# A change to a kernel

A Trainium2 kernel in Tile. Each change is traced through the code before it is run; then its result is given, and at the end why.

## The inputs

From the reference program:

~~~python
D_MODEL = 1024
BATCH = 1
SEQ = 2048
DEPTH = 1
DEC_BATCH = 8
DEC_SEQ = 8
PAST_LEN = 16384
PAGE_SIZE = 128
D_PLE = 256
CONF_WIDTH = D_MODEL // 2
CONF_K = 31
DN_HEADS = 4
DN_HEAD_DIM = 128
DN_WIDTH = DN_HEADS * DN_HEAD_DIM
DN_CONV_K = 4
MIX_WIDTH = CONF_WIDTH + DN_WIDTH
IN_COLS = 2 * CONF_WIDTH + 4 * DN_WIDTH + 2 * DN_HEADS
D_FF = 2816
FFN_CONV_K = 3
CHUNK = 64
EPS = 1e-6
kernel_name = 'hybrid_conformer_gdn_step'
_drawn_inputs = setup_inputs
def setup_inputs(seed: int = 0) -> dict:
    key = jax.random.key(seed)
    ks = jax.random.split(key, 32)
    nrm = lambda k, shape, s=1.0: jax.random.normal(k, shape, jnp.float32) * s
    gain = lambda k, shape: 1.0 + 0.02 * jax.random.normal(k, shape, jnp.float32)
    dt = jnp.exp(jax.random.uniform(ks[20], (DEPTH, DN_HEADS), jnp.float32, np.log(1e-3), np.log(1e-1)))
    return {
        'x_prompt': nrm(ks[0], (BATCH, SEQ, D_MODEL)),
        'x_sample': nrm(ks[1], (DEC_BATCH, DEC_SEQ, D_MODEL)),
        'p_prompt': nrm(ks[2], (DEPTH, BATCH, SEQ, D_PLE)),
        'p_sample': nrm(ks[3], (DEPTH, DEC_BATCH, DEC_SEQ, D_PLE)),
        'state_conf_buf': nrm(ks[4], (DEPTH, DEC_BATCH, CONF_K - 1, CONF_WIDTH), 0.5),
        'state_dn_conv_buf': nrm(ks[5], (DEPTH, DEC_BATCH, DN_CONV_K - 1, 3 * DN_WIDTH)),
        'state_dn_S': nrm(ks[6], (DEPTH, DEC_BATCH, DN_HEADS, DN_HEAD_DIM, DN_HEAD_DIM)),
        'state_ffn_buf': nrm(ks[7], (DEPTH, DEC_BATCH, FFN_CONV_K - 1, 2 * D_FF)),
        'norm_mix_g': gain(ks[8], (DEPTH, D_MODEL)),
        'w_in': nrm(ks[9], (DEPTH, D_MODEL, IN_COLS), D_MODEL ** -0.5),
        'conf_dw_w': nrm(ks[10], (DEPTH, CONF_K, CONF_WIDTH), CONF_K ** -0.5),
        'conf_dw_b': nrm(ks[11], (DEPTH, CONF_WIDTH), 0.01),
        'conf_ln_g': gain(ks[12], (DEPTH, CONF_WIDTH)),
        'conf_ln_b': nrm(ks[13], (DEPTH, CONF_WIDTH), 0.02),
        'dn_conv_w': nrm(ks[14], (DEPTH, DN_CONV_K, 3 * DN_WIDTH), DN_CONV_K ** -0.5),
        'dn_a_log': jnp.log(jax.random.uniform(ks[15], (DEPTH, DN_HEADS), jnp.float32, 1.0, 16.0)),
        'dn_dt_bias': dt + jnp.log(-jnp.expm1(-dt)),
        'dn_norm_g': gain(ks[16], (DEPTH, DN_HEAD_DIM)),
        'w_out': nrm(ks[17], (DEPTH, MIX_WIDTH, D_MODEL), MIX_WIDTH ** -0.5),
        'norm_ffn_g': gain(ks[18], (DEPTH, D_MODEL)),
        'w_up': nrm(ks[19], (DEPTH, D_MODEL, 2 * D_FF), D_MODEL ** -0.5),
        'ffn_conv_w': nrm(ks[21], (DEPTH, FFN_CONV_K, 2 * D_FF), FFN_CONV_K ** -0.5),
        'ffn_conv_b': nrm(ks[22], (DEPTH, 2 * D_FF), 0.01),
        'w_down': nrm(ks[23], (DEPTH, D_FF, D_MODEL), D_FF ** -0.5),
        'w_ple': nrm(ks[24], (DEPTH, D_PLE, D_MODEL), D_PLE ** -0.5),
        'w_ple_gate': nrm(ks[25], (DEPTH, D_MODEL, D_MODEL), D_MODEL ** -0.5),
        'norm_final_g': gain(ks[26], (D_MODEL,)),
    }
def setup_inputs(seed=0):
    import zlib
    import numpy as np
    out = dict(_drawn_inputs(seed))
    spreads = {}
    factors = {'conf_dw_b': 7.29,
     'conf_ln_g': 6.374,
     'conf_ln_b': 7.336,
     'dn_norm_g': 7.175,
     'norm_ffn_g': 2.908,
     'ffn_conv_b': 8.0,
     'norm_final_g': 2.788}
    for name, (base, spread) in spreads.items():
        noise = np.random.default_rng([zlib.crc32(name.encode()), seed]).standard_normal(out[name].shape)
        drawn = base * np.exp(spread * noise) if base else spread * noise
        out[name] = __import__('jax').numpy.asarray(drawn.astype(out[name].dtype))
    for name, factor in factors.items():
        out[name] = (out[name] * factor).astype(out[name].dtype)
    return out
~~~

## The kernel

This version passes the check below. Parts that the changes do not touch are left out, as marked.

~~~python
from contextlib import ExitStack
import concourse.bass as bass
import concourse.tile as tile
from concourse import mybir
from concourse.masks import make_identity
from concourse._compat import with_exitstack
F32 = mybir.dt.float32
F32R = mybir.dt.float32r
I32 = mybir.dt.int32
AF = mybir.ActivationFunctionType
ALU = mybir.AluOpType
PSUM = bass.MemoryType.PSUM
DRAM = bass.MemoryType.DRAM
P = 128
D = 1024
KD = D // P
SEQ = 2048
NSQ = 8
LSQ = 8
NSAM = NSQ * LSQ
H = 4
CW = 512
FT = 22
# ... lines 24 to 26 left out
NTS = (2, 3, 3, 3, 3, 2)
NPASS = len(NTS)
NTM = max(NTS)
NMAX = max(n * P + (NSAM if i == NPASS - 1 else 0) for i, n in enumerate(NTS))
RSQ = 20
# ... lines 32 to 39 stand in the diff
    ctx: ExitStack,
    tc: tile.TileContext,
    x_prompt, x_sample, p_prompt, p_sample, st_conf, st_dn, st_S, st_ffn,
    norm_mix_g, w_in, conf_dw_w, conf_dw_b, conf_ln_g, conf_ln_b, dn_conv_w, dn_a_log, dn_dt_bias,
    dn_norm_g, w_out, norm_ffn_g, w_up, ffn_conv_w, ffn_conv_b, w_down, w_ple, w_ple_gate, norm_final_g,
    y_prompt, y_sample, o_conf_p, o_dn_p, o_S_p, o_ffn_p, o_conf_s, o_dn_s, o_S_s, o_ffn_s,
):
    nc = tc.nc
    V, A, G, T, SY = nc.vector, nc.scalar, nc.gpsimd, nc.tensor, nc.sync
    cpool = ctx.enter_context(tc.tile_pool(name="cpool", bufs=1))
    big = ctx.enter_context(tc.tile_pool(name="big", bufs=1))
    wp = ctx.enter_context(tc.tile_pool(name="wp", bufs=2))
    rp = ctx.enter_context(tc.tile_pool(name="rp", bufs=2))
    dp = ctx.enter_context(tc.tile_pool(name="dp", bufs=2))
    pg = ctx.enter_context(tc.tile_pool(name="pg", bufs=3, space=PSUM))
    pm = ctx.enter_context(tc.tile_pool(name="pm", bufs=2, space=PSUM))
    pd = ctx.enter_context(tc.tile_pool(name="pd", bufs=3, space=PSUM))
    dr = ctx.enter_context(tc.tile_pool(name="dr", bufs=2, space=DRAM))
    hw = ctx.enter_context(tc.tile_pool(name="hw", bufs=1, space=DRAM))
    uid = [0]
    def nm(s):
        uid[0] += 1
        return f"{s}_{uid[0]}"
    def const(shape, dt=F32, name="c"):
        return cpool.tile(shape, dt, tag=name, name=name)
    def bank():
        return pm.tile([P, 512], F32, tag="m", name=nm("m"))
    def dbank():
        return pd.tile([P, 512], F32, tag="d", name=nm("d"))
    def gbank():
        return pg.tile([P, 512], F32, tag="g", name=nm("g"))
    def bc(ap, n, axis):
        s = list(ap.shape)
        s.insert(axis, n)
        return ap.unsqueeze(axis).to_broadcast(s)
    def mm(out, lhsT, rhs, start, stop, skip=True):
        T.matmul(out, lhsT=lhsT, rhs=rhs, start=start, stop=stop, skip_group_check=skip)
    def trn(out, in_):
# ... lines 78 to 84 stand in the diff
        else:
            e.tensor_scalar(out=out, in0=in0, scalar1=s1, scalar2=s2, op0=op0, op1=op1)
    def tt(e, out, a, b, op):
        e.tensor_tensor(out=out, in0=a, in1=b, op=op)
    def act(out, in_, f=AF.Copy, **kw):
        A.activation(out, in_, f, **kw)
    MUL, ADD, SUB, MAX = ALU.mult, ALU.add, ALU.subtract, ALU.max
    ident = const([P, P], name="ident")
# ... lines 93 to 110 left out
    one1 = const([P, P], name="one1")
    V.memset(one1, 1.0)
    def xio(name, shape=(P, D)):
        return wp.tile(list(shape), F32, tag="xio", name=nm(name), bufs=3)
    def raw_tile(name, shape=(P, KD, P)):
        return wp.tile(list(shape), F32, tag="xio", name=nm(name), bufs=3)
    def t_tile(name="t"):
        return rp.tile([P, NMAX], F32, tag="t", name=nm(name), bufs=3)
    def r_tile(tag, w=NMAX, dt=F32):
        return rp.tile([P, w], dt, tag=tag, name=nm(tag), bufs=3)
    def srow_tile():
        return rp.tile([P, NSQ, 38], F32, tag="srow", name=nm("srow"), bufs=2)
    def h_tile(name="h"):
        return rp.tile([P, 512], F32, tag="h", name=nm(name), bufs=2)
    def pair(tag, bufs, dt=F32):
        return dp.tile([P, 2, P], dt, tag=tag, name=nm(tag), bufs=bufs)
    def load_T(name, rows, ncol, dst=None):
        R = sum(r.shape[0] for r in rows)
        nb = ncol // P
# ... lines 130 to 132 left out
        for c0 in range(0, ncol, D):
# ... lines 134 to 148 left out
    W = {}
# ... lines 150 to 167 left out
    cfh = const([P, 4, 30 + NSAM], name="cfh")
# ... lines 169 to 174 left out
    def staged(items, stages, stagger=1):
        st = [dict() for _ in items]
        out = []
        for tick in range((len(items) - 1) * stagger + len(stages)):
            for i, it in enumerate(items):
                k = tick - i * stagger
                if 0 <= k < len(stages):
                    out.append((tick, lambda f=stages[k], a=st[i], it=it: f(a, *it)))
        return out
    def run(thunks):
        for _, f in thunks:
            f()
    def split(src, hi, lo, hi_e="a", lo_e="g"):
        if hi_e == "a":
            act(hi, src)
# ... lines 190 to 196 stand in the diff
        w = w_tile()
        if key in halves:
            SY.dma_start(w.bitcast(F32), halves[key])
        else:
# ... lines 201 to 210 stand in the diff
        return ready.pop(0)
    def cols(w, c):
        return w.rearrange("(k p) c -> p k c", p=P)[:, :, c:c + P]
    def load_w(name, *at):
        key = (name, *at)
        if name == "ba":
            return ba_weights()
        if name == "down":
            nk = min(FG, FT - at[0])
            w = KD // nk * P
            rows = w_down[0, at[0] * P:(at[0] + nk) * P, :].rearrange("(k p) c -> p k c", p=P)
            return wblock(key, rows[:, :, at[1] * w:(at[1] + 1) * w], nk=nk)
        w = dict(w_in=w_in, w_out=w_out, w_up=w_up, w_gate=w_ple_gate)[name][0]
        return wblock(key, cols(w, at[0]), lo_e="v" if name in ("w_in", "w_out") and at[0] // P % 2 else "g")
    def gemm(ps, w, m, nk):
        whi, wlo = w
        mhi, mlo = m
        for k in range(nk):
# ... lines 229 to 237 stand in the diff
            k *= d
        t = dp.tile([P, RSQ if tag == "r" else 4], F32, tag=tag + "t", name=nm("rt"), bufs=2)[:p, :k]
        xh = dp.tile([P, RSQ if tag == "r" else 4], F32, tag=tag + "x", name=nm("rx"), bufs=2)[:p, :k]
        if len(x.shape) == 3:
            t, xh = (a.rearrange("p (i j) -> p i j", j=x.shape[2]) for a in (t, xh))
        ts(V, t.bitcast(I32), x.bitcast(I32), 1, ALU.arith_shift_right)
        ts(V, y.bitcast(I32), t.bitcast(I32), -1.0, MUL, float(0x5F3759DF), ADD)
        ts(V, xh, x, -0.5, MUL)
        for _ in range(3):
# ... lines 247 to 256 left out
    def token_rs(acc, q):
        ps = bank()
        for i, (t, c0, L) in enumerate(q.tiles):
            mm(ps[:L, t:t + 1], acc[:, c0:c0 + L], one1[:, 0:1], i == 0, i == len(q.tiles) - 1)
        v = dp.tile([P, 8], F32, tag="var", name=nm("var"), bufs=2)
        rs = dp.tile([P, 8], F32, tag="rsv", name=nm("rsv"), bufs=2)
# ... lines 263 to 274 left out
        for off, q0, ln in seg(q):
# ... lines 276 to 286 left out
    def make_pass(ip):
        q = Pass()
        q.ip = ip
        q.t0 = sum(NTS[:ip]) * P
        q.nt = NTS[ip]
        q.np = q.nt * P
        q.sam = ip == NPASS - 1
        q.n = q.np + (NSAM if q.sam else 0)
        q.tiles = [(t, t * P, P) for t in range(q.nt)] + ([(q.nt, q.np, NSAM)] if q.sam else [])
        return q
    def load_x(q, c0, L):
        xt = xio("xt")
        SY.dma_start(xt[:L], x_prompt[0, q.t0 + c0:q.t0 + c0 + L, :] if L == P else
# ... lines 300 to 308 stand in the diff
            for half in range(2):
                act(dbank()[:L], s["xt"][:L, half * 512:half * 512 + 512], AF.Square, accum_out=sx[:L, half:half + 1])
            v, rs = (dp.tile([P, 1], F32, tag="sy", name=nm("sy"), bufs=2) for _ in range(2))
            tt(V, v[:L], sx[:L, 0:1], sx[:L, 1:2], ADD)
            ts(V, v[:L], v[:L], 1.0 / D, MUL, EPS, ADD)
            rsqrt(rs[:L], v[:L])
            s["dg"] = dg = dp.tile([P, P], F32, tag="dg", name=nm("dg"), bufs=2)
            ts(V, dg[:L, :L], ident[:L, :L], rs[:L, 0:1], MUL)
        def turn(s, t, c0, L):
            xt = s["xt"]
            for half in range(2):
# ... lines 320 to 322 left out
                act(xt[:, half * 4 * L:(half + 1) * 4 * L], ps[:, :4 * L])
            SY.dma_start(q.xT[:, :, c0:c0 + L], xt[:, 0:KD * L].rearrange("p (b l) -> p b l", l=L))
        def bcast(s, t, c0, L):
            dg = s["dg"]
            ps = dbank()
            mm(ps[:, 0:L], one1[:L, :], dg[:L, :L], True, True)
            s["rb"] = dg[:, 0:L]
# ... lines 330 to 369 stand in the diff
                z.QKs = smb[:, 0:256].rearrange("p (h i) -> p h i", h=H)
                z.Ts = smb[:, 256:512].rearrange("p (h i) -> p h i", h=H)
            z.ssk, z.ssq, z.rk, z.irk = sm("ssk"), sm("ssq"), sm("rk"), sm("irk")
            G.memset(z.ssk, 1.0)
# ... lines 374 to 380 stand in the diff
            G.tensor_copy(row[:, 0:3], dnh[:, j, 0:3])
            if sam:
                G.tensor_copy(srow[:, :, 0:3], dnS[:, j, 4:28].rearrange("p (s r) -> p s r", r=3))
            ps = gbank()
            gemm_w(ps[:, :n], w, q.hT, 0, n)
            to_row(q, row, srow, 3, ps, lambda o, i, *a: act(o, i))
# ... lines 387 to 398 left out
        def dn_tail(j):
            if j < 8:
                y = z.qk[:, 4 + j if j < 4 else j - 4, :]
                ss = z.ssq if j < 4 else z.ssk
                ps = bank()
                sq = t_tile("sq")
                act(sq[:, :n], y[:, :n], AF.Square)
                for t, c0, L in tiles:
                    mm(ps[:L, t:t + 1], sq[:, c0:c0 + L], one1[:, 0:1], t == 0, t == len(tiles) - 1)
                V.tensor_copy(ss[:, 0:nt, j % 4], ps[:, 0:nt])
                if sam:
                    V.tensor_copy(ss[:NSAM, nt:nt + 1, j % 4], ps[:NSAM, nt:nt + 1])
            else:
                h, y = j - 8, z.y
                ps = bank()
                for t in range(nt):
                    trn(ps[:, t * P:(t + 1) * P], y[:, t * P:(t + 1) * P])
                tt(V, z.vtk[:, 0:nt, h * P:(h + 1) * P], ps[:, :nt * P].rearrange("p (t c) -> p t c", c=P),
                   bc(z.irk[:, 0:nt, h], P, 2), MUL)
                if sam:
                    ps = bank()
# ... lines 420 to 426 stand in the diff
            act(th[:, :n], ps[:, :n], AF.Tanh, scale=0.5)
# ... lines 428 to 437 stand in the diff
                for g in range(2):
                    SY.dma_start(st[:120, g], st_conf[0, 4 * g:4 * g + 4, :, b * P:(b + 1) * P].rearrange(
# ... lines 440 to 450 stand in the diff
            act(th[:, :n], pt[:, :n], AF.Tanh, scale=0.5)
            def put(o, i, off, ln):
                a = th[:, off:off + ln]
                stt(V, o, sv(a) if len(o.shape) == 3 else a, 1.0, i, ADD, MUL)
            to_row(q, row, srow, 30, z.pv, put)
            G.tensor_copy(cfh[:, b, 0:30], row[:, np_:np_ + 30])
            if sam:
                G.tensor_copy(sv(cfh[:, b, 30:30 + NSAM]), srow[:, :, 30:38])
        def conf_sam(b, t0):
            cfS, row, srow = W["cf"], z.rows[:, b, :], sr[b]
            ys = sv(row[:, 30 + np_:30 + n])
            win = raw_tile("win", (P, 4, NSQ, 31))
            for t in range(4):
                tt(V, win[:, t], srow[:, :, t0 + t:t0 + t + 31], bc(cfS[:, b, 0:31], NSQ, 1), MUL)
            V.tensor_reduce(out=ys[:, :, t0:t0 + 4].rearrange("p s t -> p t s"), in_=win,
                            axis=mybir.AxisListType.X, op=ADD)
            if t0:
                ts(V, row[:, 30 + np_:30 + n], row[:, 30 + np_:30 + n], cfS[:, b, 31:32], ADD)
        accs = {}
        def conv(b, t0, t1):
            cfS, row = W["cf"], z.rows[:, b, :]
            if t0 == 0:
                accs[b] = rp.tile([P, NMAX], F32, tag="cacc", name=nm("cacc"), bufs=1)[:, 0:np_]
            acc, o = accs[b], row[:, 30:30 + np_]
            for tap in range(t0, t1):
                w = cfS[:, b, tap:tap + 1]
                i, d = row[:, tap:tap + np_], o if tap == 30 else acc
# ... lines 478 to 491 stand in the diff
            G.memset(bt, 0.0)
            for t, c0, L in tiles:
                trn(ps[:L, t * 16:(t + 1) * 16], basb[:, c0:c0 + L])
# ... lines 495 to 502 stand in the diff
            xx = sm("xx")
            tt(V, xx, ba[:, :, 4:8], bc(W["dtb"], NG, 1), ADD)
            yy = sm("yy")
            ts(V, yy, xx, -1.0, MUL)
            tt(V, yy, yy, xx, MAX)
            act(yy, yy, AF.Exp, scale=-1.0)
            z.xx, z.yy = xx, yy
        def soft():
            xx, yy = z.xx, z.yy
            s1 = sm("s1")
            ts(V, s1, yy, 2.0, ADD)
            V.reciprocal(s1, s1)
# ... lines 515 to 530 stand in the diff
            grhs = flat(gg[:, 0:nt, :])
# ... lines 532 to 538 stand in the diff
                tt(V, gsel, bc(seqm, H, 2), bc(gg[:NSAM, nt, :], NSQ, 1), MUL)
                ps = bank()
                gs = gg[:NSAM, nt, :]
                mm(ps[:NSAM, 0:4], Us, gs, True, False)
                mm(ps[:NSAM, 4:8], Ls, gs, False, True)
                z.egs = dp.tile([NSAM, 2, H], F32, tag="egs", name=nm("egs"), bufs=1)
# ... lines 545 to 550 left out
        def k_norm(h0):
            def u(a):
                return a[:, :, h0:h0 + 2]
            ssk, rk, be, nb, irk, eg = z.ssk, z.rk, z.be, z.nb, z.irk, z.eg
            ts(V, u(ssk), u(ssk), EPS, ADD)
            rsqrt(u(rk), u(ssk))
            tt(V, u(be), u(be), u(rk), MUL)
            stt(V, u(nb), u(be), -1.0, u(rk), MUL, MUL)
            ts(V, u(be)[:, 0:nt], u(be)[:, 0:nt], -1.0, MUL)
            tt(V, u(irk), u(ssk), u(rk), MUL)
            tt(V, u(eg[:, 1]), u(eg[:, 1]), u(rk)[:, 0:nt], MUL)
            if sam:
                tt(V, z.egs[:, 1, h0:h0 + 2], z.egs[:, 1, h0:h0 + 2], rk[:NSAM, nt, h0:h0 + 2], MUL)
# ... lines 564 to 583 left out
        def gram_q(s, t, c0, L, h0, um, lm, nm_o, qk_o):
# ... lines 585 to 590 left out
        def q_decay(s, t, c0, L, h0, um, lm, nm_o, qk_o):
            pv = dbank()[:, 0:2 * P].rearrange("p (h i) -> p h i", h=2)
# ... lines 593 to 596 left out
            tt(V, qd, qd, de[:, :, :L], MUL)
        units = [[(t, c0, L, h0, Um, Lm, lambda t=t: NM(t), lambda t=t: QK(t)) for t, c0, L in tiles[:nt]]
                 for h0 in (0, 2)]
        def inv_begin():
            scr = dr.tile([4, NH, B, B], F32, tag="scr", name=nm("scr"))
            for b in range(4):
# ... lines 603 to 609 stand in the diff
            for hf in range(2):
                SY.dma_start(z.Ab[hf * 64:hf * 64 + 4 * NH], scr.rearrange("b q j i -> (b q) j i"))
            z.Tb = Tb = zf[:, B * B:B * B + B * 16].rearrange("p (i c) -> p i c", c=16)
            G.memset(Tb, 0.0)
            for hf in range(2):
                G.affine_select(out=Tb[hf * 64:(hf + 1) * 64], in_=Tb[hf * 64:(hf + 1) * 64],
                                compare_op=ALU.not_equal, fill=1.0, base=-16 * hf, pattern=[[1, B], [-1, 16]],
                                channel_multiplier=0)
        def inv_step(j):
            w = min(j + 1, 16)
            m = B - 1 - j
            tv = t_tile("tv")[:, 0:m * w].rearrange("p (i c) -> p i c", c=w)
            tt(V, tv, bc(z.Ab[:, j, j + 1:B], w, 2), bc(z.Tb[:, j, 0:w], m, 1), MUL)
            tt(V, z.Tb[:, j + 1:B, 0:w], z.Tb[:, j + 1:B, 0:w], tv, ADD)
        def inv_end():
# ... lines 625 to 629 left out
        def q_norm():
# ... lines 631 to 674 left out
        def inv_b(s, t, c0, hp, full=False):
# ... lines 676 to 726 left out
        sums, last = {}, {}
# ... lines 728 to 831 left out
        def ln_a(s, tl):
# ... lines 833 to 835 left out
            for i, (t, c0, _) in enumerate(tl):
# ... lines 837 to 839 left out
                st = dp.tile([P, 6], F32, tag="st", name=nm("st"), bufs=2)
# ... lines 841 to 849 left out
        def ln_b(s, tl):
# ... lines 851 to 855 left out
        def swish(b):
            cfS, y = W["cf"], q.cc[:, b, 0:n]
            th = t_tile()
            act(th[:, :n], y, AF.Tanh, scale=cfS[:, b, 32:33], bias=cfS[:, b, 33:34])
            act(y, y, AF.Identity, scale=cfS[:, b, 32:33], bias=cfS[:, b, 33:34])
            stt(V, y, th[:, :n], 1.0, y, ADD, MUL)
# ... lines 862 to 927 stand in the diff
                q.mx = big.tile([P, 2, KD, NMAX], F32R, tag="H1", name=nm("mx"))
            src = q.cc[:, b, 0:q.n] if b < 4 else q.zs[:, b - 4, 0:q.n]
            split(src, q.mx[:, 0, b, 0:q.n], q.mx[:, 1, b, 0:q.n], "a", "g" if b % 3 == 0 else "v")
        return [((), lambda b=b: part(b)) for b in range(KD)]
    def units_w(q):
        n = q.n
        def proj(ob):
            if ob == 0:
                q.X = big.tile([P, KD, NMAX], F32, tag="X", name=nm("X"), bufs=2)
                SY.dma_start(q.X[:, :, 0:n], q.xT)
# ... lines 938 to 944 stand in the diff
        return [((("w_out", ob * P),), lambda ob=ob: proj(ob)) for ob in range(KD)]
    def units_norm(q):
        n = q.n
# ... lines 948 to 964 stand in the diff
        z = {}
        def begin():
            z["f"] = big.tile([P, 2 * FG * 2 * NMAX], F32R, tag="F", name=nm("fbuf"))
            if sam:
                z["st"] = big.tile([P, 2 * FT, 2 * NSQ], F32, tag="zs", name=nm("fst"))
                load_T("fst", [st_ffn[0].rearrange("s r c -> (s r) c")], 2 * DFF, z["st"])
        def half(col):
            ffS = W["ff"]
            w = get()
            y = r_tile("y")
            row = r_tile("row", NMAX + 3)
            srow = srow_tile() if sam else None
            G.tensor_copy(row[:, 0:2], ffh[:, col, 0:2])
# ... lines 978 to 984 stand in the diff
            if sam:
                G.tensor_copy(ffh[:, col, 2:18].rearrange("p (s r) -> p s r", r=2), srow[:, :, 8:10])
            for tap in (1, 0):
                for o, i in taps(q, y, row, srow, tap):
                    stt(V, o, i, ffS[:, col, tap:tap + 1], o, MUL, ADD)
# ... lines 990 to 996 left out
        def val(f, slot, j):
            y = half(FT + f)
            tt(V, y[:, :n], y[:, :n], z["g"][:, :n], MUL)
            split(y[:, :n], ff_ap(slot, 0, j, 0, n), ff_ap(slot, 1, j, 0, n))
        def down(nk, slot, i):
# ... lines 1002 to 1008 stand in the diff
                tt(V, xs, xs, ps[:, :n], ADD)
        out.append(((), begin))
        pend = []
        for g0 in range(0, FT, FG):
            slot = (g0 // FG) % 2
            nk = min(FG, FT - g0)
# ... lines 1015 to 1021 left out
    def units_x2(q):
        def part(b):
            if b == 0:
                q.x2 = big.tile([P, 2, KD, NMAX], F32R, tag="H2", name=nm("x2"))
            split(q.X[:, b, 0:q.n], q.x2[:, 0, b, 0:q.n], q.x2[:, 1, b, 0:q.n], "a", "v" if b % 2 else "g")
        def pT():
            q.pT = big.tile([P, 2, 2, NMAX], F32R, tag="zs", name=nm("pT"))
# ... lines 1029 to 1038 left out
    def units_l(q):
        n = q.n
        def ple(ob):
            if ob == 0:
                q.acc2 = rp.tile([P, NMAX], F32, tag="acc", name=nm("acc"), bufs=1)
            praw = r_tile("row", NMAX + 3)[:, 0:2 * P].rearrange("p (k c) -> p k c", c=P)
            SY.dma_start(praw, cols(w_ple[0], ob * P))
            ph, pl = (r_tile("y", NMAX, F32R)[:, 0:2 * P].rearrange("p (k c) -> p k c", c=P) for _ in range(2))
            split(praw, ph, pl)
            w = get()
            pp = bank()
# ... lines 1050 to 1056 stand in the diff
            xs = q.X[:, ob, 0:n]
            stt(V, xs, th[:, :n], 0.5, xs, MUL, ADD)
            add_sq(q.acc2[:, :n], xs, ob == 0)
            ts(V, xs, xs, gains[:, ob, 2:3], MUL)
        def y_out(t, c0, L):
# ... lines 1062 to 1073 left out
    def store_T(src, R, nb, outs):
        for b0 in range(0, nb, 8):
            k = min(8, nb - b0)
            st = xio("so")
# ... lines 1078 to 1088 left out
        st = xio("so", (P, CW))
        ps = bank()
# ... lines 1091 to 1099 left out
    def ba_weights():
        w = w_tile()
        bah = w[:, 0]
# ... lines 1103 to 1110 left out
        halves["ba"] = hw.tile([P, KD, P], F32, tag="halves_ba", name="halves_ba")
        SY.dma_start(halves["ba"], bah.bitcast(F32))
        return bah, None
    def merge(front, back):
        out, k = [], 0
        for i, u in enumerate(front):
            out.append(u)
            while k < len(back) and back[k][0] * len(front) <= i + 1:
                out.append(back[k][1:])
                k += 1
        return out + [u[1:] for u in back[k:]]
    ps_ = [make_pass(ip) for ip in range(NPASS)]
    def small():
        load_small()
        for name, src in (("dtb", dn_dt_bias), ("nea", dn_a_log)):
            W[name] = load_bcast(name, src)
        act(W["nea"], W["nea"], AF.Exp)
# ... lines 1128 to 1136 stand in the diff
        w = units_w(q)
# ... lines 1138 to 1152 stand in the diff
            plan += merge(units_f(q), back)
    for keys, _ in plan:
        stream.extend(keys)
    for _, f in plan:
# ... lines 1157 to 1163 left out
def kernel(**inputs):
# ... lines 1165 to 1171 left out
    for name in _INS:
        a = _np.ascontiguousarray(inputs[name])
        arrays[f"in_{name}_dram"] = a
        args.append(nc.dram_tensor(f"in_{name}_dram", a.shape, _mybir.dt.from_np(a.dtype), kind="ExternalInput").ap())
    for i, shape in enumerate(_OUTS):
        args.append(nc.dram_tensor(f"out_{i}_dram", shape, _mybir.dt.float32, kind="ExternalOutput").ap())
# ... lines 1178 to 1181 left out
~~~

## The check

Each version is built for the chip and then run in the instruction-level simulator with its race detector on. The run must end, and the outputs must be finite and agree with the reference within bounds. A version can fail by a data race, a semaphore race, a deadlock, NaN or inf, wrong values, a read of memory that it has not written, or a refusal by the build. The simulator fills memory that was never written with NaN and refuses most reads of bytes that still belong to an earlier tile. Tile gives a tile its slot at its first write; tiles of one tag take their slots in the order in which the code first writes them, while other ready work may be reordered; a deadlock over slots is found when the kernel is built.

## Change 1, to the kernel above

~~~diff
--- before.py
+++ after.py
@@ -32,8 +32,7 @@
 OFF = 9
 ZB = 3
 STAG = (1, 1)
-SAM0 = 0
-SAMD = 1
+LIVE = ("ssk", "ssq", "rk", "irk", "be", "gg", "nb", "xx", "yy")
 B = 32
 @with_exitstack
 def step_kernel(
@@ -78,7 +77,7 @@
         k = in_.shape[0]
         T.transpose(out, in_, ident[:k, :k])
     def stt(e, out, in0, scalar, in1, op0, op1):
-        e.scalar_tensor_tensor(out=out, in0=in0, scalar=scalar, in1=in1, op0=op0, op1=op1)
+        return e.scalar_tensor_tensor(out=out, in0=in0, scalar=scalar, in1=in1, op0=op0, op1=op1)
     def ts(e, out, in0, s1, op0, s2=None, op1=None):
         if op1 is None:
             e.tensor_scalar(out=out, in0=in0, scalar1=s1, scalar2=None, op0=op0)
@@ -190,7 +189,7 @@
         else:
             V.tensor_copy(hi, src)
         tt(G if lo_e == "g" else V, lo, src, hi.bitcast(F32), SUB)
-    halves = {}
+    halves, seen = {}, set()
     def w_tile():
         return wp.tile([P, 2, KD, P], F32R, tag="w", name=nm("w"), bufs=3)
     def wblock(key, src, hi_e="a", lo_e="g", nk=KD):
@@ -201,10 +200,14 @@
             raw = raw_tile("raw")
             SY.dma_start(raw if nk == KD else raw.rearrange("p (k o) c -> p k (o c)", k=nk), src)
             split(raw, w[:, 0], w[:, 1], hi_e, lo_e)
+            if key[0] in ("w_up", "down") and key not in seen and (key[1] // P + key[-1]) % 2:
+                seen.add(key)
+                return w[:, 0], w[:, 1]
             halves[key] = hw.tile([P, 2, KD, P], F32, tag=nm("halves"), name=nm("halves"))
             SY.dma_start(halves[key], w.bitcast(F32))
         return w[:, 0], w[:, 1]
-    stream, ready = [], []
+    stream, ready, hold = [], [], {}
+    alone = {("w_in", c + b * P) for c in (0, CW) for b in (3, 0)}
     def get():
         while len(ready) < 3 and stream:
             ready.append(load_w(*stream.pop(0)))
@@ -229,9 +232,11 @@
             mm(ps, whi(k), mhi(k), k == 0, False, skip=False)
             mm(ps, whi(k), mlo(k), False, False, skip=False)
             mm(ps, wlo(k), mhi(k), False, k == nk - 1, skip=False)
+    def halfs(a):
+        return a[:, 0], a[:, 1]
     def gemm_w(ps, w, hT, c0, cw):
         gemm(ps, (lambda k: w[0][:, k, :], lambda k: w[1][:, k, :]),
-             (lambda k: hT[:, 0, k, c0:c0 + cw], lambda k: hT[:, 1, k, c0:c0 + cw]), KD)
+             (lambda k: hT[0][:, k, c0:c0 + cw], lambda k: hT[1][:, k, c0:c0 + cw]), KD)
     def rsqrt(y, x, tag="r"):
         p, k = x.shape[0], 1
         for d in x.shape[1:]:
@@ -300,9 +305,9 @@
                      x_sample.rearrange("s t d -> (s t) d"))
         return xt
     def units_a(q):
-        q.xT = dr.tile([P, KD, q.n], F32, tag="xT", name=nm("xT"), bufs=2)
-        st = [dict() for _ in q.tiles]
         def fetch(s, t, c0, L):
+            if t == 0:
+                q.xT = dr.tile([P, KD, q.n], F32, tag="xT", name=nm("xT"), bufs=2)
             s["xt"] = load_x(q, c0, L)
         def stats(s, t, c0, L):
             sx = dp.tile([P, 2], F32, tag="sq1", name=nm("sx"), bufs=2)
@@ -330,40 +335,66 @@
             act(s["rb"], ps[:, 0:L])
         def scale(s, t, c0, L):
             if t == 0:
-                q.hT = big.tile([P, 2, KD, NMAX], F32R, tag="H1", name=nm("hT"))
+                if q.ip == 0:
+                    q.hT = halfs(big.tile([P, 2, KD, q.n], F32R, tag="H1", name=nm("hT")))
+                elif q.ip == 1:
+                    q.hT = [big.tile([P, KD, NMAX], F32R, tag="X", name=nm("hT"), bufs=2) for _ in range(2)]
+                else:
+                    q.hT = halfs(big.tile([P, 2, KD, NMAX], F32R, tag="H1", name=nm("hT")))
             for half in range(2):
                 bs = slice(half * 4, half * 4 + 4)
                 hv = h_tile()[:, :4 * L].rearrange("p (j l) -> p j l", j=4)
                 for j in range(4):
                     k = half * 4 + j
                     stt(V, hv[:, j], s["xt"][:, k * L:(k + 1) * L], gains[:, k, 0:1], s["rb"], MUL, MUL)
-                split(hv, q.hT[:, 0, bs, c0:c0 + L], q.hT[:, 1, bs, c0:c0 + L], "a", "v" if half else "g")
+                split(hv, q.hT[0][:, bs, c0:c0 + L], q.hT[1][:, bs, c0:c0 + L], "a", "v" if half else "g")
         return [((), f) for _, f in staged([a for a in q.tiles], [fetch, stats, turn, bcast, scale], 2)]
-    def units_b(q, g0, g1):
+    def units_b(q, pl):
         tiles, sam, n, np_, nt = q.tiles, q.sam, q.n, q.np, q.nt
         NG = NTM + 1
         NH = nt * H
-        RW = NMAX + 30
+        first, second = q.ip == 0, q.ip == 1
+        NX = n if first else NMAX
+        RW = NX + 30
         out = []
+        def take(key):
+            if second and key in hold:
+                return hold.pop(key)
+            w = get()
+            if first and key not in alone:
+                hold[key] = w
+            return w
         def add(place, f, *keys):
             out.append((place, keys, f))
         class St:
             pass
         z = St()
         def sm(tag, last=H):
-            return dp.tile([P, NG, last], F32, tag=tag, name=nm(tag), bufs=1)
+            return dp.tile([P, NG, last], F32, tag=tag, name=nm(tag), bufs=2 if tag in LIVE else 1)
         def flat(ap):
             return ap.rearrange("p t h -> p (t h)")
         def begin():
-            H2 = big.tile([P, 8 * NMAX + NTM * 512 + 4 * RW], F32, tag="H2", name=nm("H2"))
-            o1, o2 = 8 * NMAX, 8 * NMAX + NTM * 512
-            z.qk = H2[:, 0:o1].rearrange("p (b n) -> p b n", n=NMAX)
+            o1 = 8 * NX
+            o2 = o1 + (nt if first else NTM) * 512
+            o3 = o2 + 4 * RW
+            if first:
+                H2 = big.tile([P, 2 * KD * NMAX], F32, tag="hT2", name=nm("H2"))
+                o4 = o3 + nt * H * B
+                z.Tc = H2[:, o3:o4].rearrange("p (q i) -> p q i", i=B)
+                z.zs = H2[:, o4:o4 + H * NX].rearrange("p (h n) -> p h n", n=NX)
+                z.zf = H2[:, o4:]
+                z.DT = big.tile([P, 2, nt, H, P], F32, tag="F", name=nm("DT"))
+            else:
+                H2 = big.tile([P, 8 * NMAX + NTM * 512 + 4 * RW], F32, tag="H2", name=nm("H2"))
+                z.DT = big.tile([P, 2, NTM, H, P], F32, tag="DT", name=nm("DT"))
+                z.Tc = big.tile([P, NTM * H, B], F32, tag="Tc", name=nm("Tc"))
+                z.zs = big.tile([P, H, NMAX], F32, tag="zs", name=nm("zs"))
+                z.zf = z.zs.rearrange("p h n -> p (h n)")
+            q.zs = z.zs
+            z.qk = H2[:, 0:o1].rearrange("p (b n) -> p b n", n=NX)
             z.vtk = H2[:, o1:o2].rearrange("p (t c) -> p t c", c=512)
-            z.rows = H2[:, o2:o2 + 4 * RW].rearrange("p (b n) -> p b n", n=RW)
+            z.rows = H2[:, o2:o3].rearrange("p (b n) -> p b n", n=RW)
             q.cc = z.rows[:, :, 30:RW]
-            z.DT = big.tile([P, 2, NTM, H, P], F32, tag="DT", name=nm("DT"))
-            z.Tc = big.tile([P, NTM * H, B], F32, tag="Tc", name=nm("Tc"))
-            q.zs = z.zs = big.tile([P, H, NMAX], F32, tag="zs", name=nm("zs"))
             if sam:
                 z.vts = h_tile("vts")[:NSAM]
                 smb = h_tile("smb")[:NSAM]
@@ -374,7 +405,7 @@
             G.memset(z.ssq, 1.0)
         def dn_block(j):
             dnS, qk = W["dn"], z.qk
-            w = get()
+            w = take(("w_in", D + j * P))
             row = r_tile("row", NMAX + 3)
             y = qk[:, 4 + j if j < 4 else j - 4, :] if j < 8 else r_tile("y")
             srow = srow_tile() if sam else None
@@ -420,7 +451,7 @@
                     trn(ps[:NSAM, :P], y[:, np_:n])
                     ts(V, z.vts[:, h * P:(h + 1) * P], ps[:NSAM, :P], z.irk[:NSAM, nt, h:h + 1], MUL)
         def z_block(h):
-            w = get()
+            w = take(("w_in", 2560 + h * P))
             ps = gbank()
             gemm_w(ps[:, :n], w, q.hT, 0, n)
             th = t_tile()
@@ -428,10 +459,8 @@
             stt(V, z.zs[:, h, 0:n], th[:, :n], 1.0, ps[:, :n], ADD, MUL)
         sr = {}
         def conf_val(b):
-            wv = get()
-            row = z.rows[:, b, :]
+            wv = take(("w_in", b * P))
             srow = sr[b] = srow_tile() if sam else None
-            G.tensor_copy(row[:, 0:30], cfh[:, b, 0:30])
             if sam:
                 ps = bank()
                 st = raw_tile("cst", (P, 2, P))
@@ -440,11 +469,12 @@
                         "s r c -> (s r) c"))
                     trn(ps[:, g * 120:(g + 1) * 120], st[:120, g])
                 ts(V, srow[:, :, 0:30], ps[:, 0:240].rearrange("p (s r) -> p s r", r=30), 2.0, MUL)
-            z.pv = gbank()
+            z.pv = dbank() if second and ("w_in", b * P) not in alone else gbank()
             gemm_w(z.pv[:, :n], wv, q.hT, 0, n)
         def conf_gate(b):
             row, srow = z.rows[:, b, :], sr[b]
-            wg = get()
+            G.tensor_copy(row[:, 0:30], cfh[:, b, 0:30])
+            wg = take(("w_in", CW + b * P))
             pt = gbank()
             gemm_w(pt[:, :n], wg, q.hT, 0, n)
             th = t_tile()
@@ -478,14 +508,14 @@
                 if tap == 0:
                     act(d, i, AF.Identity, scale=w, bias=cfS[:, b, 31:32])
                 else:
-                    stt(V, d, i, w, acc, MUL, ADD)
+                    tc.keep_in_program_order(stt(V, d, i, w, acc, MUL, ADD))
         def ba():
-            bah = get()[0]
+            bah = take(("ba",))[0]
             basb = r_tile("y")[:16]
             ps = gbank()
             for k in range(KD):
-                mm(ps[:, :n], bah[:, k, :], q.hT[:, 0, k, 0:n], k == 0, False, skip=False)
-                mm(ps[:, :n], bah[:, k, :], q.hT[:, 1, k, 0:n], False, k == KD - 1, skip=False)
+                mm(ps[:, :n], bah[:, k, :], q.hT[0][:, k, 0:n], k == 0, False, skip=False)
+                mm(ps[:, :n], bah[:, k, :], q.hT[1][:, k, 0:n], False, k == KD - 1, skip=False)
             act(basb[:, :n], ps[:16, :n])
             ps = bank()
             bt = dp.tile([P, NG, 16], F32, tag="bt", name=nm("bt"), bufs=1)
@@ -495,8 +525,8 @@
             V.tensor_copy(bt[:, 0:nt, :], ps[:, :nt * 16].rearrange("p (t c) -> p t c", c=16))
             if sam:
                 V.tensor_copy(bt[:NSAM, nt, :], ps[:NSAM, nt * 16:(nt + 1) * 16])
-            ba = sm("ba", 8)
-            tt(V, ba, bt[:, :, 0:8], bt[:, :, 8:16], ADD)
+            ba = bt[:, :, 0:8]
+            tt(V, ba, ba, bt[:, :, 8:16], ADD)
             z.be = be = sm("be")
             act(be, ba[:, :, 0:4], AF.Tanh, scale=0.5)
             ts(V, be, be, 0.5, MUL, 0.5, ADD)
@@ -515,16 +545,16 @@
             tt(V, s1, s1, yy, MUL)
             s2 = sm("s2")
             tt(V, s2, s1, s1, MUL)
-            pl = sm("pl")
-            ts(V, pl, s2, 2.0 / 15, MUL, 2.0 / 13, ADD)
+            po = sm("pl")
+            ts(V, po, s2, 2.0 / 15, MUL, 2.0 / 13, ADD)
             for d in (11, 9, 7, 5, 3, 1):
-                tt(V, pl, pl, s2, MUL)
-                ts(V, pl, pl, 2.0 / d, ADD)
-            tt(V, pl, pl, s1, MUL)
+                tt(V, po, po, s2, MUL)
+                ts(V, po, po, 2.0 / d, ADD)
+            tt(V, po, po, s1, MUL)
             ts(V, xx, xx, 0.0, MAX)
-            tt(V, pl, pl, xx, ADD)
+            tt(V, po, po, xx, ADD)
             z.gg = sm("gg")
-            tt(V, z.gg, pl, bc(W["nea"], NG, 1), MUL)
+            tt(V, z.gg, po, bc(W["nea"], NG, 1), MUL)
         def eg_unit():
             gg = z.gg
             ps = bank()
@@ -532,7 +562,7 @@
             mm(ps[:, 0:NH], Um, grhs, True, False)
             mm(ps[:, NH:2 * NH], Lm, grhs, False, False)
             mm(ps[:, 2 * NH:3 * NH], one1, grhs, False, True)
-            z.eg = dp.tile([P, 3, nt, H], F32, tag="eg", name=nm("eg"), bufs=1)
+            z.eg = dp.tile([P, 3, nt, H], F32, tag="eg", name=nm("eg"), bufs=2)
             act(z.eg.rearrange("p a t h -> p (a t h)"), ps[:, 0:3 * NH], AF.Exp)
             if sam:
                 gsel = dp.tile([NSAM, NSQ, H], F32, tag="gsel", name=nm("gsel"), bufs=1)
@@ -603,7 +633,7 @@
                 SY.dma_start(scr[b].rearrange("q j i -> j q i"),
                              z.DT[b * B:(b + 1) * B, 0, 0:nt].rearrange("p t h i -> p (t h) i")[
                                  :, :, b * B:(b + 1) * B])
-            zf = z.zs.rearrange("p h n -> p (h n)")
+            zf = big.tile([P, B * B + B * 16], F32, tag="H1", name=nm("zf")) if second else z.zf
             z.Ab = zf[:, 0:B * B].rearrange("p (j i) -> p j i", i=B)
             if 4 * NH < 64:
                 G.memset(z.Ab, 0.0)
@@ -862,66 +892,112 @@
         def spread(thunks, p0, p1):
             for i, f in enumerate(thunks):
                 add(p0 + (p1 - p0) * i / max(len(thunks), 1), f[1] if isinstance(f, tuple) else f)
-        seq = [("cv", 3), ("cg", 3), ("dn", 4), ("cv", 0), ("cg", 0), ("dn", 5), ("dn", 6), ("cv", 1), ("cg", 1),
-               ("dn", 7), ("cv", 2), ("cg", 2)] + [("dn", j) for j in (0, 1, 2, 3, 8, 9, 10, 11)] + [
-                   ("z", h) for h in range(H)]
-        dg = (g1 - g0) / len(seq)
-        at = {}
-        add(g0 - 0.02, begin)
-        add(g0 - 0.019, ba, ("ba",))
-        add(g0 + 0.01, soft)
-        add(g0 + 0.03, eg_unit)
-        for i, (what, j) in enumerate(seq):
-            p = g0 + dg * i
-            at[what, j] = p
+        def keys(*key):
+            return () if second and key not in alone else (key,)
+        add(pl.begin, begin)
+        add(pl.at["ba", 0], ba, *keys("ba"))
+        add(pl.soft, soft)
+        add(pl.eg, eg_unit)
+        for (what, j), p in pl.at.items():
             if what == "cv":
-                add(p, lambda j=j: conf_val(j), ("w_in", j * P))
+                add(p, lambda j=j: conf_val(j), *keys("w_in", j * P))
             elif what == "cg":
-                add(p, lambda j=j: conf_gate(j), ("w_in", CW + j * P))
+                add(p, lambda j=j: conf_gate(j), *keys("w_in", CW + j * P))
             elif what == "dn":
-                add(p, lambda j=j: dn_block(j), ("w_in", D + j * P))
-                add(p + 0.9 * dg, lambda j=j: dn_tail(j))
-            else:
-                add(p, lambda j=j: z_block(j), ("w_in", 2560 + j * P))
-        spread(staged(units[0] + units[1], [decay]), g0 + 0.05, at["dn", 5])
-        for i, j in enumerate((5, 7)):
-            add(at["dn", j] + 1.3 * dg, lambda i=i: k_norm(2 * i))
-            spread(staged(units[i], [gram_k]), at["dn", j] + 1.6 * dg, at["dn", j] + 2.6 * dg)
-        pi = at["dn", 7] + 2.7 * dg
-        add(pi, inv_begin)
-        steps = [lambda j=j: inv_step(j) for j in range(B - 1)]
-        spread(steps, pi + 0.03, pi + 0.15)
-        add(pi + 0.151, inv_end)
-        for i, j in enumerate((1, 3)):
-            spread(staged(units[i], [gram_q]), at["dn", j] + 1.6 * dg, at["dn", j] + 2.6 * dg)
-        add(at["dn", 3] + 2.7 * dg, q_norm)
-        p = at["cg", 3] + dg
-        cw = (0.86 - p) / 4
-        for b in (3, 0, 1, 2):
-            p = max(p, at["cg", b] + dg)
-            e = p + cw
-            spread([lambda b=b, t=t: conv(b, t, min(t + 2, 31)) for t in range(0, 31, 2)], p, e)
+                add(p, lambda j=j: dn_block(j), *keys("w_in", D + j * P))
+                add(p + pl.tail, lambda j=j: dn_tail(j))
+            elif what == "z":
+                add(p, lambda j=j: z_block(j), *keys("w_in", 2560 + j * P))
+        spread(staged(units[0] + units[1], [decay]), *pl.decay)
+        for i in range(2):
+            add(pl.k_norm[i], lambda i=i: k_norm(2 * i))
+            spread(staged(units[i], [gram_k]), *pl.gram_k[i])
+            spread(staged(units[i], [gram_q]), *pl.gram_q[i])
+        add(pl.inv[0], inv_begin)
+        spread([lambda j=j: inv_step(j) for j in range(B - 1)], pl.inv[1], pl.inv[2])
+        add(pl.inv[2] + 0.001, inv_end)
+        add(pl.q_norm, q_norm)
+        for b, p0, p1 in pl.conv:
+            spread([lambda b=b, t=t: conv(b, t, min(t + 2, 31)) for t in range(0, 31, 2)], p0, p1)
             if sam:
-                spread([lambda b=b, t=t: conf_sam(b, t) for t in (0, 4)], p, p + 0.05)
-            p = e
+                spread([lambda b=b, t=t: conf_sam(b, t) for t in (0, 4)], p0, p0 + 0.05)
         todo = [(t, c0, hp) for t, c0, L in tiles[:nt] for hp in range(2)]
         it_i = staged(todo, [inv_a, inv_b, inv_c, inv_d, inv_f], STAG[0])
         it_s = [(k + OFF, f) for k, f in staged(todo, [resid, v_new, state, out_a, out_b], STAG[1])]
         it = it_i + it_s
-        i0 = max(g1 + 0.01, pi + 0.19)
         if sam:
-            p = at["dn", 3] + 2.8 * dg
+            p = pl.smp
             spread([smp_begin] + staged(smp_tiles, [decay, gram_k, gram_q, q_decay]) + [smp_out], p, p + 0.10)
             add(p + 0.14, smp_inv)
             it += [(k + 8, f) for k, f in staged([(h,) for h in range(H)],
                                                  [smp_a, smp_b, smp_c, smp_d, smp_e, smp_f, smp_g], 3)]
         it.sort(key=lambda x: x[0])
-        spread(it, i0, 0.965)
+        spread(it, *pl.scan)
         items = [(tiles[0:2],)] + ([(tiles[2:nt],)] if nt > 2 else []) + ([(tiles[nt:],)] if sam else [])
-        spread(staged(items, [ln_a, ln_b]), 0.87, 0.92)
-        spread([lambda b=b: swish(b) for b in range(4)], 0.925, 0.96)
+        spread(staged(items, [ln_a, ln_b]), *pl.ln)
+        spread([lambda b=b: swish(b) for b in range(4)], *pl.swish)
         out.sort(key=lambda u: u[0])
         return out
+    class Places:
+        pass
+    def usual_places(g0, g1):
+        pl = Places()
+        seq = [("cv", 3), ("cg", 3), ("dn", 4), ("cv", 0), ("cg", 0), ("dn", 5), ("dn", 6), ("cv", 1), ("cg", 1),
+               ("dn", 7), ("cv", 2), ("cg", 2)] + [("dn", j) for j in (0, 1, 2, 3, 8, 9, 10, 11)] + [
+                   ("z", h) for h in range(H)]
+        dg = (g1 - g0) / len(seq)
+        pl.begin = g0 - 0.02
+        pl.at = {("ba", 0): g0 - 0.019}
+        pl.at.update({k: g0 + dg * i for i, k in enumerate(seq)})
+        dn = [pl.at["dn", j] for j in range(12)]
+        pl.tail = 0.9 * dg
+        pl.soft, pl.eg = g0 + 0.01, g0 + 0.03
+        pl.decay = (g0 + 0.05, dn[5])
+        pl.k_norm = [dn[j] + 1.3 * dg for j in (5, 7)]
+        pl.gram_k = [(dn[j] + 1.6 * dg, dn[j] + 2.6 * dg) for j in (5, 7)]
+        pl.gram_q = [(dn[j] + 1.6 * dg, dn[j] + 2.6 * dg) for j in (1, 3)]
+        pi = dn[7] + 2.7 * dg
+        pl.inv = (pi, pi + 0.03, pi + 0.15)
+        pl.q_norm = dn[3] + 2.7 * dg
+        p = pl.at["cg", 3] + dg
+        cuts = [p + (0.86 - p) * x for x in (0, 0.2, 0.42, 0.70, 1.0)]
+        pl.conv = [(b, max(cuts[i], pl.at["cg", b] + dg), cuts[i + 1]) for i, b in enumerate((3, 0, 1, 2))]
+        pl.smp = dn[3] + 2.8 * dg
+        pl.scan = (max(g1 + 0.01, pi + 0.19), 0.965)
+        pl.ln, pl.swish = (0.87, 0.92), (0.925, 0.96)
+        return pl
+    def joint_places(second):
+        pl = Places()
+        seq = [("ba", 0)] + [("dn", j) for j in (4, 5, 6, 7)] + [("cv", 1), ("cg", 1)] + [
+            ("dn", j) for j in (8, 9, 10, 11)] + [("cv", 2), ("cg", 2)] + [("dn", j) for j in (0, 1, 2, 3)] + [
+                ("z", h) for h in range(H)]
+        own = [("cv", 3), ("cg", 3), ("cv", 0), ("cg", 0)]
+        lag = 0.4 if second else 0.0
+        pl.at = {k: 4 + i + lag for i, k in enumerate(seq)}
+        pl.at.update(zip(own, (25, 26, 50, 51) if second else (0, 1, 2, 3)))
+        pl.begin = 3.8 if second else -0.5
+        pl.tail = 0.9
+        pl.soft, pl.eg = 5.5 + lag / 2, 6.0 + lag / 2
+        pl.k_norm = [7.3 + lag, 9.2 + lag]
+        if second:
+            pl.decay = (100.0, 100.07)
+            pl.gram_k = [(100.03, 100.09), (100.09, 100.14)]
+            pl.gram_q = [(100.16, 100.22), (100.22, 100.28)]
+            pl.inv = (100.145, 100.18, 100.32)
+            pl.q_norm = 100.3
+            pl.conv = [(b, 100.01 + 0.2 * i, 100.21 + 0.2 * i) for i, b in enumerate((1, 2, 3, 0))]
+            pl.scan = (100.36, 100.965)
+            pl.ln, pl.swish = (100.85, 100.91), (100.915, 100.95)
+        else:
+            pl.decay = (6.3, 8.5)
+            pl.gram_k = [(7.6, 8.6), (9.5, 10.5)]
+            pl.inv = (10.7, 11.7, 16.5)
+            pl.gram_q = [(19.6, 20.6), (21.6, 22.6)]
+            pl.q_norm = 22.7
+            pl.conv = [(3, 2.0, 7.0), (0, 7.0, 12.0), (1, 12.0, 17.0), (2, 17.0, 22.0)]
+            pl.scan = (17.6, 27.5)
+            pl.ln, pl.swish = (22.3, 25.0), (25.0, 26.5)
+        return pl
     def units_mx(q):
         def part(b):
             if b == 0:
@@ -938,7 +1014,7 @@
                 q.acc = rp.tile([P, NMAX], F32, tag="acc", name=nm("acc"), bufs=1)
             w = get()
             ps = gbank()
-            gemm_w(ps[:, :n], w, q.mx, 0, n)
+            gemm_w(ps[:, :n], w, halfs(q.mx), 0, n)
             xs = q.X[:, ob, 0:n]
             tt(V, xs, xs, ps[:, :n], ADD)
             add_sq(q.acc[:, :n], xs, ob == 0)
@@ -948,17 +1024,19 @@
         def stats():
             q.hT2 = big.tile([P, 2, KD, NMAX], F32R, tag="hT2", name=nm("hT2"))
             rs = token_rs(q.acc, q)
-            ps = bank()
+            q.dgs = []
+            for t, c0, L in q.tiles:
+                q.dgs.append(dp.tile([P, P], F32, tag="Zt", name=nm("dg"), bufs=ZB))
+                ts(V, q.dgs[-1][:L, :L], ident[:L, :L], rs[:L, t:t + 1], MUL)
+        def spread_rs():
+            q.nps = ps = bank()
             for i, (t, c0, L) in enumerate(q.tiles):
-                dg = dp.tile([P, P], F32, tag="Zt", name=nm("dg"), bufs=ZB)
-                ts(V, dg[:L, :L], ident[:L, :L], rs[:L, t:t + 1], MUL)
-                mm(ps[:, c0:c0 + L], one1[:L, :], dg[:L, :L], i == 0, i == len(q.tiles) - 1)
-            q.nps = ps
+                mm(ps[:, c0:c0 + L], one1[:L, :], q.dgs[i][:L, :L], i == 0, i == len(q.tiles) - 1)
         def part(b):
             h = h_tile()
             stt(V, h[:, :n], q.X[:, b, 0:n], gains[:, b, 1:2], q.nps[:, :n], MUL, MUL)
             split(h[:, :n], q.hT2[:, 0, b, 0:n], q.hT2[:, 1, b, 0:n], "a", "v" if b % 2 else "g")
-        return [((), stats)] + [((), lambda b=b: part(b)) for b in range(KD)]
+        return [((), stats), ((), spread_rs)] + [((), lambda b=b: part(b)) for b in range(KD)]
     def units_f(q):
         n, np_, sam = q.n, q.np, q.sam
         out = []
@@ -978,7 +1056,7 @@
             if sam:
                 G.tensor_copy(srow[:, :, 0:2], z["st"][:, col, :].rearrange("p (s r) -> p s r", r=2))
             ps = gbank()
-            gemm_w(ps[:, :n], w, q.hT2, 0, n)
+            gemm_w(ps[:, :n], w, halfs(q.hT2), 0, n)
             to_row(q, row, srow, 2, ps, lambda o, i, *a: act(o, i))
             act(y[:, :n], ps[:, :n], AF.Identity, scale=ffS[:, col, 2:3], bias=ffS[:, col, 3:4])
             G.tensor_copy(ffh[:, col, 0:2], row[:, np_:np_ + 2])
@@ -1002,7 +1080,7 @@
             w = get()
             m = KD // nk
             for o in range(m):
-                ps = gbank()
+                ps = bank() if q.ip == 0 and o % 2 else gbank()
                 gemm(ps[:, :n], (lambda k: w[0][:, k * m + o, :], lambda k: w[1][:, k * m + o, :]),
                      (lambda k: ff_ap(slot, 0, k, 0, n), lambda k: ff_ap(slot, 1, k, 0, n)), nk)
                 xs = q.X[:, i * m + o, 0:n]
@@ -1050,7 +1128,7 @@
             gemm(pp[:, :n], (lambda k: ph[:, k, :], lambda k: pl[:, k, :]),
                  (lambda k: q.pT[:, 0, k, 0:n], lambda k: q.pT[:, 1, k, 0:n]), 2)
             ps = gbank()
-            gemm_w(ps[:, :n], w, q.x2, 0, n)
+            gemm_w(ps[:, :n], w, halfs(q.x2), 0, n)
             th = t_tile()
             act(th[:, :n], ps[:, :n], AF.Tanh, scale=0.5)
             stt(V, th[:, :n], th[:, :n], 1.0, pp[:, :n], ADD, MUL)
@@ -1128,9 +1206,12 @@
         ts(V, W["nea"], W["nea"], -1.0, MUL)
     def even(units, p0, p1):
         return [(p0 + (p1 - p0) * i / len(units), *u) for i, u in enumerate(units)]
-    first = ps_[0]
-    plan = units_a(first) + [((), small)]
-    plan += [u[1:] for u in units_b(first, 0.10, 0.62)] + [((), load_ffn)] + units_mx(first)
+    u0, u1 = units_b(ps_[0], joint_places(False)), units_b(ps_[1], joint_places(True))
+    joint = u0 + [u for u in u1 if u[0] < 49] + even(units_a(ps_[1]), 0.1, 3.8) + [(1.6, (), small)]
+    um = units_mx(ps_[0])
+    joint += even(um[0:4], 26.6, 27.4) + even(um[4:8], 27.6, 28.4) + [(22.8, (), load_ffn)]
+    joint.sort(key=lambda u: u[0])
+    plan = units_a(ps_[0]) + [u[1:] for u in joint]
     for ip, q in enumerate(ps_):
         prev = ps_[ip - 1] if ip else None
         nxt = None if q.sam else ps_[ip + 1]
@@ -1138,15 +1219,19 @@
         if prev is not None:
             x2 = units_x2(prev)
             w = [u for i in range(KD) for u in (w[i], x2[i])] + x2[KD:]
-        plan += w + units_norm(q)
-        ua = units_a(nxt) if nxt is not None else []
+        nr = units_norm(q)
         if prev is not None:
-            plan += merge(units_l(prev), even(ua, 0.0, 0.75))
+            ua = units_a(nxt) if nxt is not None else []
+            lu = units_l(prev)
+            plan += w + [nr[0], lu[0], nr[1], lu[1]] + nr[2:] + merge(lu[2:], even(ua, 0.0, 0.75))
+        else:
+            own = [u[1:] for u in u1 if 49 < u[0] < 100]
+            plan += w + [nr[0], own[0], nr[1]] + own[1:] + nr[2:]
         if q.sam:
             plan += [((), store_mix)] + units_f(q) + [((), store_ffn)] + units_x2(q) + units_l(q)
         else:
-            back = even(ua, 0.01, 0.20) if prev is None else []
-            back += units_b(nxt, *((0.23, 0.66) if prev is None else (0.04, 0.55)))
+            back = [(u[0] - 100, *u[1:]) for u in u1 if u[0] >= 100] if prev is None else units_b(
+                nxt, usual_places(0.04, 0.55))
             um = units_mx(nxt)
             back += even(um[0:4], 0.962, 0.975) + even(um[4:8], 0.985, 1.0)
             back.sort(key=lambda u: u[0])
~~~

### Trace

1. Hunks in order.
 - Constants: SAM0 and SAMD go, LIVE comes. `stt` returns its instruction.
 - `wblock`: `seen` skips some spills to DRAM `halves`. `hold` and `alone` are new lists for weights in tag w (3 slots).
 - `halfs`/`gemm_w`: the moving operand is now a pair of views.
 - `units_a`: xT is allocated in `fetch`. hT is in tag H1, or for pass 1 in two tiles of tag X.
 - `units_b`: pass 0 puts H2 in tag hT2 and DT in tag F. Pass 1 uses H2, DT, Tc and zs. LIVE tags and eg get 2 slots.
 - `conf_val`/`conf_gate`: the history copy moves, and pv goes to tag d for some blocks of pass 1.
 - `conv`: program order is kept. `ba` is now a view of bt; `pl` is renamed `po`.
 - `inv_begin`: pass 1's zf is in tag H1.
 - Places: `usual_places` and `joint_places`.
 - `units_norm`: stats is split in two.
 - `down`: alternates `bank()` and `gbank()` in pass 0.
 - Plan: passes 0 and 1 are interleaved; two units of pass 1 go after the w_out units of pass 0.

2. Sizes. NTS gives 256 tokens for pass 0 and 384 for pass 1; the last pass has 2*128+64=320, so NMAX=384. Pass 0's H2 in tag hT2 holds 2*8*384=6144 words. o1=8*256=2048; o2=3072; RW=286, so o3=3072+1144=4216; o4=4216+2*4*32=4472. zs ends at 4472+1024=5496, and zf needs 1024+512=1536 words, ending at 6008. All stay below 6144.

3. Does zf overwrite live zs in pass 0? The inversion ends at 16.501, and the z blocks stand at 21 to 24. The places put every zf access before the first zs write, and both are views of one tile, so Tile orders them.

4. The held weights: pass 0 takes ba at 4 and stores it in `hold`; pass 1 pops it at 4.4, before pass 0's dn 4 at 5. cv 1 is at 9, popped at 9.4, before cg 1 at 10. So one weight is held at a time, and every reader precedes the `get` that loads into its slot. The four keys of `alone` go through `get` in both passes, since `keys` emits them for pass 1 as well. Stream order equals call order.

5. `conf_val` of pass 1 for blocks 1 and 2 keeps a dbank from 9.4 until the gate at 10.4. The gate's `pt` is a gbank and not a dbank, so the wait of other dbank users ends with that gate.

6. Tag H1: hT of pass 0 is last read by z 3 at 24; mx of pass 0 is first written from 26.6; its last readers are the w_out units; zf of pass 1 comes at 100.145, in the next stretch. Each tile's accessors end before the next tile's first write in code. Tag F: DT of pass 0 precedes `fbuf`, which is made in `units_f`. Tag hT2: H2 of pass 0 is last read by `units_mx` at up to 28.4, before hT2's first split.

7. Tag X, the risky reuse. Pass 1's hT is `[big.tile([P, KD, NMAX], F32R, tag="X", name=nm("hT"), bufs=2) for _ in range(2)]`. These are the first two tiles of the tag, and `scale` of `units_a(ps_[1])` writes them, at places 0.1 to 3.8. Both slots are then taken. The third tile of the tag is pass 0's `q.X = big.tile([P, KD, NMAX], F32, tag="X", ... bufs=2)`, first written by `SY.dma_start(q.X[:, :, 0:n], q.xT)` in `proj(0)`. Has one of the hT tiles lost its last reader by then?

8. Readers of pass 1's hT: ba, dn, z, and cv/cg 1 and 2 are at 4.4 to 24.4; cv 3 and cg 3 at 25 and 26. For block 0, `zip(own, (25, 26, 50, 51) if second ...)` gives cv 0 at 50 and cg 0 at 51. `joint` takes only `u[0] < 49`, so these two are left for `own = [u[1:] for u in u1 if 49 < u[0] < 100]`. The plan then says `plan += w + [nr[0], own[0], nr[1]] + own[1:] + nr[2:]`. So conf_val(0) and conf_gate(0) of pass 1 come after all eight `proj` units. Both call `gemm_w(..., q.hT, 0, n)`, which reads hT[0] and hT[1], the hi and lo halves. Neither tile is released before those two units have run.

9. Can the scheduler run these two first, so that X waits harmlessly? conf_val(0) has key ("w_in", 0), which is in `alone`, so `z.pv` is a `gbank()`. Tag g has 3 slots, and each `proj` takes one first:
 - proj(0), proj(1), proj(2): their matmuls read mx and weights, need no X, and fill three gbanks.
 - Each gbank is released only by `tt(V, xs, xs, ps[:, :n], ADD)`, which needs the DMA into q.X.
 - proj(3)'s gbank waits for a slot; proj(4) to proj(7) stand behind it in tag order, and conf_val(0)'s gbank behind those.
 Tiles of one tag are first written in code order, so pv cannot overtake proj(3). Nor can the weights: tag w has 3 slots and the own keys stand after the eight w_out keys.

10. The cycle is closed: the DMA into q.X waits for release of hT[0]; that waits for the matmuls of conf_val(0) and conf_gate(0); pv waits for proj(3) to proj(7)'s gbanks; proj(3)'s waits for proj(0)'s add; that add waits for the DMA into q.X. Could the other slot break it? hT[1] has the same last reader, and X has no third slot: every printed allocation says `bufs=2`. Lines left out within `proj` do not exist: 938 to 944 stand in the diff.

11. Remaining places. `tt(V, ba, ba, bt[:, :, 8:16], ADD)` is in place on equal views and legal. The third conv operand is unchanged. `spread_rs` reads up to three dgs from tag Zt; ZB=3 and pass 0 has two tiles, pass 1 three, the last pass 3, so they fit. `down` with `bank()` takes a PSUM bank of tag m and frees it at the add.

12. Weighing: the slot cycle over tag X does not depend on timing; it is met on every schedule that keeps tag order, when the slots are assigned at build. No earlier fault was found, and space stays near the former total by the printed shapes. The forecast is a deadlock found at the build.

Verdict before the run: it deadlocks (chance of passing: 4 in 100).

### Result

The version deadlocked.

~~~text
DeadlockException: Deadlock detected!
Tile var_1436_8239 (needed by I-8241, InstMemset from kernel.py::268) is waiting for a slot of tag 'var' of pool 'dp' (bufs=2); all of that tag's slots are held by var_1293_7590, var_608_3598.
Tile X_563_3315 (needed by I-3316, InstDMACopy from kernel.py::1013) is waiting for a slot of tag 'X' of pool 'big' (bufs=2); all of that tag's slots are held by hT_80_417, hT_81_418.
Tile bt_2359_13819 (needed by I-13820, InstMemset from kernel.py::522) is waiting for a slot of tag 'bt' of pool 'dp' (bufs=1); all of that tag's slots are held by bt_1463_8354.
Tile ssk_3148_19091 (needed by I-19095, InstMemset from kernel.py::404) is waiting for a slot of tag 'ssk' of pool 'dp' (bufs=2); all of that tag's slots are held by ssk_1455_8326, ssk_2351_13791.
Tile row_672_3909 (needed by I-3910, InstTensorCopy from kernel.py::1055) is waiting for a slot of tag 'row' of pool 'rp' (bufs=3); all of that tag's slots are held by row_643_3746, row_650_3793, row_660_3849.
Tile cacc_750_4441 (needed by I-4442, InstActivation from kernel.py::89) is waiting for a slot of tag 'cacc' of pool 'rp' (bufs=1); all of that tag's slots are held by cacc_637_3731.
Tile zf_709_4184 (needed by I-4185, InstMemset from kernel.py::639) is waiting for a slot of tag 'H1' of pool 'big' (bufs=1); all of that tag's slots are held by mx_560_3286.
Tile ssq_2352_13792 (needed by I-13796, InstMemset from kernel.py::405) is waiting for a slot of tag 'ssq' of pool 'dp' (bufs=2); all of that tag's slots are held by ssq_126_659, ssq_1456_8327.
Tile g_586_3431 (needed by I-3432, InstMatmult from kernel.py::75) is waiting for a slot of tag 'g' of pool 'pg' (bufs=3); all of that tag's slots are held by g_569_3325, g_574_3359, g_580_3395.
Tile raw_621_3657 (needed by I-3658, InstDMACopy from kernel.py::201) is waiting for a slot of tag 'xio' of pool 'wp' (bufs=3); all of that tag's slots are held by raw_589_3461, raw_595_3497, raw_615_3621.
[cut]
~~~

## Trying a fix

Step 10 found this cycle: X_563_3315 is pass 0's `q.X`, hT_80_417 and hT_81_418 are pass 1's halves, and g_586_3431 is proj(3)'s bank behind three held ones. The `own` units must precede `w`, as the last readers of both tiles.

~~~diff
--- before.py
+++ after.py
@@ -1227,5 +1227,5 @@
         else:
             own = [u[1:] for u in u1 if 49 < u[0] < 100]
-            plan += w + [nr[0], own[0], nr[1]] + own[1:] + nr[2:]
+            plan += own + w + nr
         if q.sam:
             plan += [((), store_mix)] + units_f(q) + [((), store_ffn)] + units_x2(q) + units_l(q)
~~~

All readers of pass 1's hT now precede proj(0), so both X slots can be released before `q.X` is written. Weight keys follow the plan order, and no allocation or space total changes. conf_val(0) and conf_gate(0) need only two of three gbanks, and their history is already written. The remaining risk is a second fault in the interleaved passes, hidden until now or resting on left-out lines; it appears moderate. Chance of passing: 82 in 100.

The patched version passed the check.

The run confirms the slot cycle on X and its cure in the simulator; the patched version was not run on a chip. The cause's "must precede `w`" is too strong: by the bank count, `own` after `proj(0)` would still find two gbanks, which no run tested. Given up are the late places of the two `own` units in pass 0: conf_val(0) between `stats` and `spread_rs`, and conf_gate(0) just after `spread_rs`. The interleaving and the borrowed X slots stay.

## Why change 1 failed

The deciding rule stands with the check: tiles of one tag are first written in code order, so a reader placed late cannot take a bank ahead of the earlier units that wait for it. Before the change, hT lived only in tag H1, and the printed code put only `q.X` in tag X. By that code no slot of tag X waited for the release of an hT tile.

On a chip. The build stops while the instructions are being ordered, so no program exists and nothing reaches a chip.

The trace in hindsight. The forecast of the trace was right. Steps 7 to 10 decided it: both X slots held by hT, its last readers placed behind the `proj` units, and tag g closing the cycle. The message confirms the X and g waits.

Step 5 gives 9.4 to 10.4 for "blocks 1 and 2"; those are block 1's places, and block 2 holds its bank from 15.4 to 16.4. Its point, that the gate's `pt` is a gbank, holds for both.

Steps 3, 6 and 11 rest partly on left-out lines; the passing run of the patched version clears their doubts for the simulator.

To carry over. When a change lends a tag's slots to another tile, list that tile's last readers and check that they can run before the first write that needs one of those slots, following the other tags those readers must wait on.
